# A change to a kernel

A Trainium2 kernel in Tile. Each change is traced through the code before it is run; then its result is given, and at the end why.

## The inputs

From the reference program:

~~~python
D_MODEL = 1024
BATCH = 1
SEQ = 256
DEPTH = 2
GRID_W = 64
MEM_LEN = 256
HEAD_DIM = 64
Q_BLOCK = 128
ROPE_THETA = 10000.0
LN_EPS = 1e-5
RMS_EPS = 1e-6
NA_HEADS = 4
NA_ROWS = 8
NA_COLS = 16
GQA_HEADS = 8
GQA_KV_HEADS = 2
GQA_GROUP = GQA_HEADS // GQA_KV_HEADS
MLA_HEADS = 4
MLA_Q_RANK = 256
MLA_KV_RANK = 128
MLA_NOPE = 64
MLA_ROPE = 32
MLA_V = 64
N_BRANCH = 3
A_WIDTH = NA_HEADS * HEAD_DIM
B_WIDTH = GQA_HEADS * HEAD_DIM
C_WIDTH = MLA_HEADS * MLA_V
IN_SPLITS = (A_WIDTH, A_WIDTH, A_WIDTH,
             B_WIDTH, GQA_KV_HEADS * HEAD_DIM, GQA_KV_HEADS * HEAD_DIM,
             MLA_Q_RANK, MLA_KV_RANK, MLA_ROPE,
             N_BRANCH * D_MODEL)
IN_COLS = sum(IN_SPLITS)
MEM_HEADS = 4
MEM_HEAD_DIM = D_MODEL // MEM_HEADS
D_FF = ((8 * D_MODEL // 3 + 127) // 128) * 128
N_EXPERTS = 8
TOP_K = 2
N_DENSE = (DEPTH + 1) // 2
N_MOE = DEPTH // 2
ALPHA = (2 * DEPTH) ** 0.25
BETA = (8 * DEPTH) ** -0.25
kernel_name = 'hybrid_natten_gqa_mla_moe_encoder'
~~~

The reference program's inputs, by name, type and shape:

~~~text
x: float32 [1, 256, 1024]
mem: float32 [1, 256, 1024]
emb_ln_g: float32 [1024]
emb_ln_b: float32 [1024]
w_in: float32 [2, 1024, 5024]
na_rpb: float32 [2, 4, 15, 31]
gqa_q_norm: float32 [2, 64]
gqa_k_norm: float32 [2, 64]
mla_q_norm: float32 [2, 256]
mla_kv_norm: float32 [2, 128]
mla_w_uq: float32 [2, 256, 384]
mla_w_ukv: float32 [2, 128, 512]
w_proj_a: float32 [2, 256, 1024]
w_proj_b: float32 [2, 512, 1024]
w_proj_c: float32 [2, 256, 1024]
w_out: float32 [2, 1024, 1024]
mem_wq: float32 [2, 1024, 1024]
mem_wkv: float32 [2, 1024, 2048]
mem_wo: float32 [2, 1024, 1024]
ln_g: float32 [2, 3, 1024]
ln_b: float32 [2, 3, 1024]
ffn_w_gu: float32 [1, 1024, 5632]
ffn_w_down: float32 [1, 2816, 1024]
moe_router: float32 [1, 1024, 8]
moe_w_gu: float32 [1, 8, 1024, 5632]
moe_w_down: float32 [1, 8, 2816, 1024]
~~~

## The kernel

This version passes the check below. Parts that the changes do not touch are left out, as marked.

~~~python
from contextlib import ExitStack
import numpy as np
import concourse.bass as bass
import concourse.tile as tile
from concourse import mybir
FT = mybir.dt.float32
FR = mybir.dt.float32r
BF = mybir.dt.bfloat16
I32 = mybir.dt.int32
U32 = mybir.dt.uint32
AF = mybir.ActivationFunctionType
OP = mybir.AluOpType
AX = mybir.AxisListType
PSUM = bass.MemoryType.PSUM
DEPTH, S, D, M = 2, 256, 1024, 256
GRID_W = 64
NA_ROWS, NA_COLS = 8, 16
DFF, E = 2816, 8
ALPHA = float((2 * DEPTH) ** 0.25)
LN_EPS, RMS_EPS = 1e-5, 1e-6
NEG = -1.0e30
CAP = 128
class Pack:
    def __init__(self, name, K, chunks, groups):
        self.name, self.K, self.chunks, self.groups = name, K, chunks, groups
        self.off, o = {}, 0
        for c, (c0, cn) in enumerate(chunks):
            for g, (k0, kn) in enumerate(groups):
                self.off[c, g] = o
                o += 128 * kn * cn
        self.size = o
    def host(self, w, out):
        w3 = w.reshape(self.K // 128, 128, w.shape[1])
        for c, (c0, cn) in enumerate(self.chunks):
            for g, (k0, kn) in enumerate(self.groups):
                o = self.off[c, g]
                out[o:o + 128 * kn * cn].reshape(128, kn, cn)[:] = \
                    w3[k0:k0 + kn, :, c0:c0 + cn].transpose(1, 0, 2)
def cut(a, b, n):
    return [(i, min(n, b - i)) for i in range(a, b, n)]
ALL = [(0, 8)]
IN_ORDER = [(0, 512), (768, 1952), (512, 768), (1952, 5024)]
P_IN = Pack("w_in", D, cut(1024, 1536, 256) + cut(0, 512, 256) + cut(1952, 5024, 256), ALL)
P_TM = Pack("w_tm", D, [(512, 512), (1536, 416)], cut(0, 8, 4))
P_PROJ = Pack("w_proj", D, cut(0, 1024, 256), ALL)
P_OUT = Pack("w_out", D, cut(0, 1024, 512), cut(0, 8, 4))
P_Q = Pack("mem_wq", D, cut(0, 1024, 256), ALL)
P_K = Pack("mem_wk", D, cut(0, 1024, 256), ALL)
P_V = Pack("mem_wv", D, cut(1024, 2048, 512), cut(0, 8, 4))
P_O = Pack("mem_wo", D, cut(0, 1024, 512), cut(0, 8, 4))
P_FU = Pack("ffn_gu", D, [x for j in range(0, DFF, 256) for x in ((j, 256), (DFF + j, 256))], ALL)
GUC = [x for j in range(6) for x in ((j * 512, min(512, DFF - j * 512)),
                                     (DFF + j * 512, min(512, DFF - j * 512)))]
P_GU = Pack("gu", D, GUC, cut(0, 8, 4))
P_FD = Pack("ffn_dn", DFF, cut(0, 1024, 512), [(0, 2)] + cut(2, 22, 4))
P_DN = Pack("dn", DFF, cut(0, 1024, 512), cut(0, 22, 4))
MIX = [P_IN, P_TM, P_PROJ, P_OUT, P_Q, P_K, P_V, P_O]
def _rope(seq, rot):
    t = np.arange(seq)
    row = (t // GRID_W).astype(np.float32)
    col = (t % GRID_W).astype(np.float32)
    n = rot // 4
    inv = (10000.0 ** (-np.arange(n, dtype=np.float32) / np.float32(n))).astype(np.float32)
    ang = np.concatenate([row[:, None] * inv, col[:, None] * inv], axis=-1).astype(np.float32)
    c, s = np.cos(ang), np.sin(ang)
    cc = np.concatenate([c, c], 1).astype(np.float32)
    ss = np.concatenate([-s, s], 1).astype(np.float32)
    return np.ascontiguousarray(np.stack([cc, ss], 1).reshape(2, 128, 2, rot).transpose(1, 0, 2, 3))
def _bias(rpb):
    t = np.arange(S)
    r, c = t // GRID_W, t % GRID_W
    c0 = np.clip(c - NA_COLS // 2, 0, GRID_W - NA_COLS)
    inside = (c[None, :] >= c0[:, None]) & (c[None, :] < c0[:, None] + NA_COLS)
    dr = r[None, :] - r[:, None] + NA_ROWS - 1
    dc = np.clip(c[None, :] - c[:, None] + NA_COLS - 1, 0, 2 * NA_COLS - 2)
    out = np.full((DEPTH, 4, S, S), NEG, np.float32)
    out[:, :, inside] = rpb[:, :, dr[inside], dc[inside]]
    return np.ascontiguousarray(out.reshape(DEPTH, 4, 2, 128, S).transpose(0, 1, 3, 2, 4))
# ... lines 79 to 122 left out
def bcast(ap, off, n):
    return bass.AP(tensor=ap.tensor, offset=ap.offset + off, ap=[[0, 128], [1, n]])
def f32(ap):
    return ap.bitcast(FT)
class K:
    def __init__(self, ctx, tc, I, out):
        self.tc, self.nc, self.I, self.out = tc, tc.nc, I, out
        nc = self.nc
        P = lambda **kw: ctx.enter_context(tc.tile_pool(**kw))
        self.const = P(name="const", bufs=1)
        self.wp = P(name="wp", bufs=3)
        self.hl = None
        self.tp = P(name="tp", bufs=1)
        self.nT = 0
        self.xp = P(name="xp", bufs=2)
        self.sm = P(name="sm", bufs=4)
        self.mm = P(name="mm", bufs=3, space=PSUM)
        self.ps = P(name="ps", bufs=2, space=PSUM)
        c = self.const
        self.idn = c.tile([128, 128], FT, name="idn")
        nc.sync.dma_start(self.idn, I["eye"])
        self.half = c.tile([128, 1], FT, name="half")
        nc.vector.memset(self.half, -0.5)
        self.raws = [(self.wp, "raw")]
        self.cuts = 2
        self.piece = (1024, 6)
        self.base = {}
        o = 0
        for l in range(DEPTH):
            for p in MIX:
                self.base[p.name, l] = o
                o += p.size
    def unit(self, src, base, pk, c, g, blocks=False):
        nc = self.nc
        cn, (k0, kn) = pk.chunks[c][1], pk.groups[g]
        n = kn * cn
        pool, tag = self.raws[0]
        self.raws.append(self.raws.pop(0))
        raw = pool.tile([128, kn, cn], FT, name="raw", tag=tag, bufs=3 if pool is self.wp else 1)
        nc.sync.dma_start(raw.rearrange("p k c -> p (k c)"),
                          bass.AP(tensor=src.tensor, offset=src.offset + base + pk.off[c, g], ap=[[n, 128], [1, n]]))
        kp = kn if blocks else self.piece[0] // cn
        out = []
        for a, b in [(0, c) for c in range(cn // 128)] if blocks else [(k, 0) for k in range(0, kn, kp)]:
            ks = slice(a, min(kn, a + kp))
            cs = slice(b * 128, b * 128 + 128) if blocks else slice(0, cn)
            shape = [128, ks.stop - a, cs.stop - cs.start]
            hi, lo = (self.hl.tile(shape, FR, name=z, tag=z, bufs=self.piece[1]) for z in ("hi", "lo"))
            nc.scalar.activation(hi, raw[:, ks, cs], AF.Copy)
            m = -(-shape[1] // self.cuts)
            for k in range(0, shape[1], m):
                kk = slice(k, min(k + m, shape[1]))
                nc.vector.tensor_tensor(lo[:, kk], raw[:, a:][:, kk, cs], f32(hi[:, kk]), op=OP.subtract)
            out.append((k0 + a, shape[1], hi, lo))
        return out
    def chunk(self, src, base, pk, c, blocks=False):
        return [u for g in range(len(pk.groups)) for u in self.unit(src, base, pk, c, g, blocks)]
    def mix(self, pk, l, c, blocks=False):
        return self.chunk(self.I["wm"], self.base[pk.name, l], pk, c, blocks)
    def mm3(self, out, a, b, first, last, **kw):
        t = self.nc.tensor
        t.matmul(out, a[0], b[0], start=first, stop=False, **kw)
        t.matmul(out, a[0], b[1], start=False, stop=False, **kw)
        t.matmul(out, a[1], b[0], start=False, stop=last, **kw)
    def tm(self, ps, xT, units, t0, KT=8, first=True):
        for k0, kn, hi, lo in units:
            for k in range(kn):
                kk = k0 + k
                self.mm3(ps, [x[:, kk, t0:t0 + 128] for x in xT], (hi[:, k], lo[:, k]),
                         first and kk == 0, kk == KT - 1)
    def fm(self, ps, xT, unit, ks=range(8)):
        k0, kn, hi, lo = unit
        for k in ks:
            self.mm3(ps, (hi[:, k], lo[:, k]), [x[:, k, :] for x in xT], k == ks[0], k == ks[-1])
    def split(self, src, hi, lo, scale=None):
        nc = self.nc
        if scale is None:
            nc.scalar.activation(hi, src, AF.Copy)
            nc.vector.tensor_tensor(lo, src, f32(hi), op=OP.subtract)
        else:
            nc.scalar.activation(hi, src, AF.Copy, scale=scale)
            nc.vector.scalar_tensor_tensor(lo, src, scale, f32(hi), op0=OP.mult, op1=OP.subtract)
    def T8(self, name, move=1):
        self.nT += move
        return [self.tp.tile([128, 8, S], FR, name=name + s, tag=f"T{self.nT % 2}{s}") for s in "hl"]
    def load_ln(self, i):
        gb = self.wp.tile([128, 2, 2, D // 2], FT, name="gb", tag="raw")
        for h in range(2):
            self.nc.sync.dma_start(gb[:, h].rearrange("p a d -> p (a d)"), bcast(self.I["lnv"], (2 * i + h) * D, D))
        return gb
    def rsqrt(self, out, v, n):
        self.nc.gpsimd.tensor_tensor(out, v, self.half.to_broadcast([128, n]), op=OP.pow)
    def stats(self, y, t, i):
        if t == i == 0:
            self.st = [self.sm.tile([128, 2, 6], FT, name="st") for _ in range(2)]
        self.nc.vector.bn_stats(self.st[t][:, i], y[:, t, i * 512:(i + 1) * 512])
    def ln(self, y, t, gb, out, then=None):
        nc = self.nc
        ag = self.sm.tile([128, 2], FT, name="ag")
        nc.vector.bn_aggr(ag, self.st[t])
        rs = self.sm.tile([128, 2], FT, name="rs")
        nc.vector.tensor_scalar(rs[:, 1:2], ag[:, 1:2], LN_EPS, None, op0=OP.add)
        self.rsqrt(rs[:, 0:1], rs[:, 1:2], 1)
        for i in range(2):
            cs = slice(i * 512, i * 512 + 512)
            nc.vector.scalar_tensor_tensor(out[:, t, cs], y[:, t, cs], ag[:, 0:1], gb[:, i, 0],
                                           op0=OP.subtract, op1=OP.mult)
            nc.vector.scalar_tensor_tensor(out[:, t, cs], out[:, t, cs], rs[:, 0:1], gb[:, i, 1],
                                           op0=OP.mult, op1=OP.add)
            if then:
                then(i)
    def ln_all(self, y, i, gb=None):
# ... lines 235 to 237 left out
        for t in range(2):
            def transpose(j):
                p = self.ps.tile([128, 4, 128], FT, name="pt", tag="t")
                for b in range(4):
                    c = (4 * j + b) * 128
                    nc.tensor.transpose(p[:, b, :], y[:, t, c:c + 128], self.idn)
                self.split(p, *(z[:, 4 * j:4 * j + 4, t * 128:(t + 1) * 128] for z in xT))
            self.ln(y, t, gb, y, transpose)
        return xT
    def residual(self, units_of, xT, x):
        for i in range(2):
            u = units_of(i)
            for t in range(2):
                p = self.mm.tile([128, 512], FT, name="pm", tag="mm")
                self.tm(p, xT, u, t * 128)
                self.add(x, t, i, p)
    def add(self, x, t, i, p):
        a = x[:, t, i * 512:i * 512 + 512]
        self.nc.vector.scalar_tensor_tensor(a, a, ALPHA, p, op0=OP.mult, op1=OP.add)
        self.stats(x, t, i)
    def fm_unit(self, xT, u):
        p = self.mm.tile([128, 2, S], FT, name="pm", tag="mm")
        for b in range(2):
            self.fm(p[:, b], xT, u[b])
        return p
    def tm_unit(self, xT, u):
        p = self.mm.tile([128, 2, u[0][2].shape[2]], FT, name="pm", tag="mm")
        for t in range(2):
            self.tm(p[:, t], xT, u, t * 128)
        return p
    def scores(self, qs, ks):
        ps = [self.ps.tile([128, 2, S], FT, name="psc", tag="s") for _ in qs]
        n = len(qs[0])
        for t in range(2):
            for i in range(n):
                for a, b in ((0, 0), (0, 1), (1, 0)):
                    for p, q, k in zip(ps, qs, ks):
                        self.nc.tensor.matmul(p[:, t], q[i][a][:, t * 128:(t + 1) * 128], k[i][b],
                                              start=i + a + b == 0, stop=i == n - 1 and a == 1)
        return ps
    def softmax(self, pool, p, bias):
        nc = self.nc
        nm = self.sm.tile([128, 2], FT, name="nm")
        sm = self.sm.tile([128, 2], FT, name="sums")
        e = pool.tile([128, 2, S], FT, name="e", tag="e", bufs=4 if pool.name.startswith("mx") else 3)
        src = p
        if bias is not None:
            nc.vector.tensor_tensor(e, p, bias, op=OP.add)
            src = e
        nc.vector.tensor_reduce(nm, src, axis=AX.X, op=OP.max, negate=True)
        for t in range(2):
            nc.scalar.activation(e[:, t], src[:, t], AF.Exp, bias=nm[:, t:t + 1], accum_out=sm[:, t:t + 1])
        r = self.sm.tile([128, 2], FT, name="r")
# ... lines 291 to 294 left out
    def turned(self, pool, e):
        nc = self.nc
        pt = self.ps.tile([128, 2, S], FT, name="ptr", tag="t")
        for kt in range(2):
            for t in range(2):
                nc.tensor.transpose(pt[:, kt, t * 128:(t + 1) * 128], e[:, t, kt * 128:(kt + 1) * 128], self.idn)
        eT = [pool.tile([128, 2, S], FR, name="eT" + s, tag="eT" + s, bufs=2)
              for s in "hl"]
        self.split(pt, *eT)
        return eT
    def pair(self, pool, qs, ks, vs, biases, dst):
        ps = self.scores([[q] for q in qs], [[k] for k in ks])
        es = [self.softmax(pool, p, b) for p, b in zip(ps, biases)]
        eTs = [self.turned(pool, e) for e in es]
        o = self.ps.tile([64, 2, S], FT, name="pv", tag="o", bufs=1)
        for i in range(2):
            for kt in range(2):
                self.mm3(o[:, i], [z[:, kt] for z in vs[i]], [z[:, kt] for z in eTs[i]], kt == 0, kt == 1)
            self.split(o[:, i], *(z[i * 64:i * 64 + 64] for z in dst))
    def head_p(self, pool, q, k):
        return self.softmax(pool, self.scores([q], [k])[0], None)
    def head_out(self, pool, e, v, put):
        eT = self.turned(pool, e)
        for j in range(v[0].shape[2] // 128):
            o = self.ps.tile([128, S], FT, name="pv", tag="o", bufs=1)
            for kt in range(2):
                self.mm3(o, [z[:, kt, j * 128:j * 128 + 128] for z in v], [z[:, kt, :] for z in eT],
                         kt == 0, kt == 1)
            put(j, o)
    def rope(self, pool, out, x, tab, H, n):
        nc = self.nc
        h = n // 2
        cb = tab[:, 0, None, :].to_broadcast([128, H, n])
        t = pool.tile([128, H, n], FT, name="rt", tag="e", bufs=4)
        for a, b in ((0, h), (h, 0)):
            nc.vector.tensor_tensor(t[:, :, a:a + h], x[:, :, b:b + h],
                                    tab[:, 1, None, a:a + h].to_broadcast([128, H, h]), op=OP.mult)
        nc.vector.tensor_tensor(out, x, cb, op=OP.mult)
        nc.vector.tensor_tensor(out, out, t, op=OP.add)
    def qk(self, A, name):
        return [A.tile([128, 4, S], FR, name=name + z, tag="qk" + z, bufs=3) for z in "hl"]
    def mixer(self, l, x, xT):
        nc, tc, I = self.nc, self.tc, self.I
        with tc.tile_pool(name=f"mx{l}", bufs=1) as A:
            z2, z3 = (self.tp.tile([128, 2, n], FT, name="z" + s, tag=f"T{(self.nT + 1) % 2}{s}")
# ... lines 340 to 343 left out
            def gate(i, c):
                g = A.tile([128, 2, S], FT, name="g2", bufs=2) if i else gt[:, c]
                nc.scalar.activation(g, self.fm_unit(xT, self.mix(P_IN, l, 4 + 4 * i + c, True)), AF.Tanh, scale=0.5)
                gts[i, c] = g
            av = [A.tile([128, 2, 256], FR, name="av" + s) for s in "hl"]
            cv = [A.tile([128, 2, 4, 64], FR, name="cv" + s) for s in "hl"]
            bv = [A.tile([128, 2, 128], FR, name="bv" + s) for s in "hl"]
            with tc.tile_pool(name=f"mb{l}", bufs=1) as B:
# ... lines 352 to 357 left out
            gt = A.tile([128, 4, 2, S], FT, name="gt")
# ... lines 359 to 374 left out
            for j in range(2):
                bias = []
                for i in range(2):
                    bias.append(A.tile([128, 2, S], FT, name="bias", tag="bias", bufs=2))
# ... lines 379 to 390 left out
    def latent_w(self, l, A, B):
        nc, I = self.nc, self.I
        mg = B.tile([128, 3], FT, name="mg")
        nc.sync.dma_start(mg, I["mg"][l])
        raw = self.wp.tile([128, 2048], FT, name="raw", tag="raw")
# ... lines 396 to 398 left out
        uqs = A.tile([128, 2, 2, 384], FR, name="uqs", tag="gt")
# ... lines 400 to 402 left out
        ukvs = [A.tile([128, 512], FR, name="ukv" + s, tag="g2", bufs=2) for s in "hl"]
        self.split(ukv, *ukvs, scale=mg[:, 2:3])
        return uqs, ukvs
    def latent_in(self, l, xT, z, av):
        u = self.mix(P_TM, l, 1)
        for t in range(2):
            p = self.mm.tile([128, 512], FT, name="pm", tag="mm")
            self.tm(p[:, :416], xT, u, t * 128)
            self.nc.scalar.activation(z[:, t], p[:, :160], AF.Copy)
            self.split(p[:, 160:416], *(v[:, t] for v in av))
    def latent(self, l, z3, cv, uqs, ukvs, A, B):
        nc, I = self.nc, self.I
        tcc = B.tile([128, 2, 2, 32], FT, name="tcc")
        nc.sync.dma_start(tcc, I["rope_c"])
        kr = B.tile([128, 2, 1, 32], FT, name="kr")
        cq, ck = self.qk(A, "cq"), self.qk(A, "ck")
        for t in range(2):
            ts = slice(t * 128, t * 128 + 128)
            ss = self.sm.tile([128, 2], FT, name="ss")
            junk = A.tile([128, 256], FT, name="junk", tag="e", bufs=4)
# ... lines 423 to 426 left out
            rs = self.sm.tile([128, 2], FT, name="rs2")
            self.rsqrt(rs, ss, 2)
            p = self.ps.tile([128, 4, 128], FT, name="pt", tag="t")
            for j in range(3):
                nc.tensor.transpose(p[:, j, :], z3[j // 2][:, t, j % 2 * 128:j % 2 * 128 + 128], self.idn)
            cT = [A.tile([128, 3, 128], FR, name="cT" + s, tag="eT" + s, bufs=2) for s in "hl"]
            self.split(p[:, :3], *cT)
            zq = A.tile([128, 4, 96], FT, name="zq", tag="bias", bufs=2)
            kf = A.tile([128, 4, 96], FT, name="kf", tag="bias", bufs=2)
            p = self.ps.tile([128, 512], FT, name="pu", tag="s")
# ... lines 437 to 439 left out
            p = self.ps.tile([128, 4, 2, 64], FT, name="pu", tag="s")
            self.mm3(p.rearrange("p a b c -> p (a b c)"), [z[:, 2] for z in cT], ukvs, True, True)
            nc.scalar.activation(kf[:, :, :64], p[:, :, 0], AF.Copy, scale=rs[:, 1:2])
            nc.scalar.activation(cv[0][:, t], p[:, :, 1], AF.Copy, scale=rs[:, 1:2])
            nc.vector.scalar_tensor_tensor(cv[1][:, t], p[:, :, 1], rs[:, 1:2], f32(cv[0][:, t]),
                                           op0=OP.mult, op1=OP.subtract)
            self.rope(A, zq[:, :, 64:], zq[:, :, 64:], tcc[:, t], 4, 32)
            self.rope(A, kr[:, t], z3[1][:, t, None, 128:], tcc[:, t], 1, 32)
            nc.vector.tensor_copy(kf[:, :, 64:], kr[:, t].to_broadcast([128, 4, 32]))
            for src, dst in ((zq, cq), (kf, ck)):
                p = self.ps.tile([128, 4, 128], FT, name="pt", tag="t")
# ... lines 451 to 454 left out
    def grouped_in(self, l, xT, z2, bv):
        nc = self.nc
        u = self.mix(P_TM, l, 0)
        for t in range(2):
            p = self.mm.tile([128, 512], FT, name="pm", tag="mm")
            self.tm(p, xT, u, t * 128)
            nc.scalar.activation(z2[:, t, :512], p, AF.Copy)
        p = self.tm_unit(xT, self.mix(P_IN, l, 0))
        nc.scalar.activation(z2[:, :, 512:], p[:, :, :128], AF.Copy)
        self.split(p[:, :, 128:], *bv)
    def grouped(self, l, z2, A, B, between):
        nc, I = self.nc, self.I
        gt = A.tile([128, 2, 4, 64], FT, name="gqk", tag="bias", bufs=2)
# ... lines 468 to 470 left out
        tab = A.tile([128, 2, 2, 2, 64], FT, name="tab", tag="bias", bufs=2)
# ... lines 472 to 476 left out
        bk = [A.tile([128, 1, S], FR, name="bk" + s) for s in "hl"]
        for t in range(2):
            ts = slice(t * 128, t * 128 + 128)
            zt = z2[:, t].rearrange("p (h d) -> p h d", d=64)
            ss = self.sm.tile([128, 10], FT, name="ss10")
            for h0, h1 in ((0, 8), (8, 10)):
                junk = A.tile([128, h1 - h0, 64], FT, name="junk", tag="e", bufs=4)
                nc.scalar.activation(junk, zt[:, h0:h1], AF.Square)
                nc.vector.tensor_reduce(ss[:, h0:h1], junk, axis=AX.X, op=OP.add)
            nc.vector.tensor_scalar(ss[:, :8], ss[:, :8], 64 * RMS_EPS, None, op0=OP.add)
            nc.vector.tensor_scalar(ss[:, 8:], ss[:, 8:], 1.0 / 64, RMS_EPS, op0=OP.mult, op1=OP.add)
            rs = self.sm.tile([128, 10], FT, name="rs10")
            self.rsqrt(rs, ss, 10)
            qp = A.tile([128, 4, 2, 64], FT, name="qp", tag="e", bufs=4)
# ... lines 491 to 497 left out
            p = self.ps.tile([128, 4, 128], FT, name="pt", tag="t")
# ... lines 499 to 501 left out
            p = self.ps.tile([128, 4, 128], FT, name="pt", tag="t")
# ... lines 503 to 507 left out
    def merge(self, l, c, gt, yT, mT, A):
        nc = self.nc
        u = self.mix(P_PROJ, l, c, True)
        m = A.tile([128, 2, S], FT, name="m", tag="e", bufs=4)
        for i, ks in ((0, range(0, 2)), (1, range(4, 8)), (2, range(2, 4))):
            p = self.ps.tile([128, 2, S], FT, name="pp", tag="s")
            for b in range(2):
                self.fm(p[:, b], yT, u[b], ks)
            if i == 0:
                nc.vector.scalar_tensor_tensor(m, gt[i], 1.0, p, op0=OP.add, op1=OP.mult)
            else:
                t = A.tile([128, 2, S], FT, name="mt", tag="e", bufs=4)
                nc.vector.scalar_tensor_tensor(t, gt[i], 1.0, p, op0=OP.add, op1=OP.mult)
                nc.vector.tensor_tensor(m, m, t, op=OP.add)
        self.split(m, *(z[:, 2 * c:2 * c + 2] for z in mT), scale=0.5)
    def mem_in(self, A):
        raw = self.wp.tile([128, 8, M], FT, name="memr", tag="raw")
        self.nc.sync.dma_start(raw, self.I["memT"])
        self.mT = [A.tile([128, 8, M], FR, name="mem" + s) for s in "hl"]
        self.split(raw, *self.mT)
    def mem_keys(self, l, A, between):
        self.kT = [A.tile([128, 8, M], FR, name="mk" + s) for s in "hl"]
        for c in range(4):
            self.mem_k(l, c)
            if c == 0:
                r = between()
        return r
    def mem_k(self, l, c):
        self.split(self.fm_unit(self.mT, self.mix(P_K, l, c, True)), *(z[:, 2 * c:2 * c + 2] for z in self.kT))
    def mem_v(self, l, c):
        u = self.mix(P_V, l, c)
        for t in range(2):
            p = self.mm.tile([128, 512], FT, name="pm", tag="mm")
            self.tm(p, self.mT, u, t * 128)
            self.split(p, *(z[:, t, c * 512:c * 512 + 512] for z in self.v))
    def cross(self, l, x, A, keys):
        self.mem_in(A)
        self.v = [A.tile([128, 2, D], FR, name="mv" + s) for s in "hl"]
        norm = lambda: self.ln_all(x, 1 + 3 * l)
        if keys:
            xT, ahead = self.mem_keys(l, A, norm), 0
        else:
            xT, ahead = norm(), 1
            self.mem_v(l, 0)
# ... lines 552 to 555 left out
        def out(h, e):
            def put(j, o):
                self.split(o, *(z[:, 2 * h + j, :] for z in oT))
            self.head_out(A, e, [z[:, :, h * 256:h * 256 + 256] for z in self.v], put)
        before = None
        for h in range(4):
            e = self.head_p(A, [[z[:, 2 * h + i] for z in qT] for i in range(2)],
                            [[z[:, 2 * h + i] for z in self.kT] for i in range(2)])
            if h in ((0, 2), (1,))[ahead]:
                self.mem_v(l, ahead + ((0, 2), (1,))[ahead].index(h))
            if before:
                out(*before)
            before = (h, e)
        out(*before)
        self.residual(lambda c: self.mix(P_O, l, c), oT, x)
    def ffn(self, x, xT, A):
        nc, I = self.nc, self.I
        if True:
            hT = [A.tile([128, 22, S], FR, name="hT" + s, bufs=1) for s in "hl"]
            for j in range(11):
                sa = A.tile([128, 2, S], FT, name="sa")
                nc.scalar.activation(sa, self.fm_unit(xT, self.chunk(I["wf"], 0, P_FU, 2 * j, True)), AF.Silu)
                h = A.tile([128, 2, S], FT, name="h")
# ... lines 579 to 581 left out
            p = {(t, c): (self.ps if t else self.mm).tile([128, 512], FT, name="pd", tag="s" if t else "mm")
                 for t in range(2) for c in range(2)}
            for g in range(len(P_FD.groups)):
                u = [self.unit(I["wf"], P_FU.size, P_FD, c, g) for c in range(2)]
                for t in range(2):
                    for c in range(2):
                        self.tm(p[t, c], hT, u[c], t * 128, KT=22)
            for t in range(2):
                for c in range(2):
                    self.add(x, t, c, p[t, c])
    def route(self, x, xT, A, B):
        nc, I = self.nc, self.I
        wr = B.tile([128, 8, E], FT, name="wr", tag="hT")
        nc.sync.dma_start(wr, I["wr"])
        wrs = B.tile([128, 8, 2, E], FR, name="wrs", tag="st")
        self.split(wr, wrs[:, :, 0], wrs[:, :, 1])
        ji = B.tile([128, 128], I32, name="ji", tag="hT")
        nc.gpsimd.iota(ji, pattern=[[1, 128]], base=0, channel_multiplier=-1)
        before = B.tile([128, 128], BF, name="before", tag="h")
        nc.vector.tensor_scalar(before, ji, 0.0, None, op0=OP.is_gt)
        ones = B.tile([128, 128], BF, name="ones", tag="st")
        nc.vector.memset(ones, 1.0)
        io = A.tile([128, S], FT, name="io")
        nc.gpsimd.iota(io, pattern=[[1, S]], base=0, channel_multiplier=0, allow_small_or_imprecise_dtypes=True)
        self.io = io
        lt = B.tile([2 * E, S], FT, name="lt", tag="sl", bufs=1)
        sel = A.tile([128, 2, E], BF, name="sel")
        gate = A.tile([128, 2, E], FT, name="gate")
        for t in range(2):
            ts = slice(t * 128, t * 128 + 128)
            p = self.ps.tile([2 * E, 128], FT, name="plt", tag="o", bufs=1)
            for k in range(8):
                for i in range(2):
                    nc.tensor.matmul(p, wrs[:, k].rearrange("p a e -> p (a e)"), xT[i][:, k, ts],
                                     start=k == 0 and i == 0, stop=k == 7 and i == 1)
            nc.vector.tensor_copy(lt[:, ts], p)
            p = self.ps.tile([128, 2, E], FT, name="pr", tag="t")
            nc.tensor.transpose(p.rearrange("p a e -> p (a e)"), lt[:, t * 128:t * 128 + 128], self.idn[:16, :16])
            lg = self.sm.tile([128, 2, E], FT, name="lg")
            nc.vector.tensor_copy(lg[:, 0], p[:, 0])
            nc.vector.tensor_tensor(lg[:, 1], lg[:, 0], p[:, 1], op=OP.add)
            mx = self.sm.tile([128, 8], FT, name="mx")
            ix = self.sm.tile([128, 8], U32, name="ix")
            nc.vector.max(mx, lg[:, 1])
            nc.vector.max_index(ix, mx, lg[:, 1])
            fx = self.sm.tile([128, 8], FT, name="fx")
            nc.vector.tensor_copy(fx, ix)
            w = self.sm.tile([128, 4], FT, name="w")
            nc.vector.tensor_tensor(w[:, 0:1], mx[:, 1:2], mx[:, 0:1], op=OP.subtract)
            nc.scalar.activation(w[:, 1:2], w[:, 0:1], AF.Exp)
            nc.vector.tensor_scalar(w[:, 0:1], w[:, 1:2], 1.0, None, op0=OP.add)
            nc.vector.reciprocal(w[:, 2:3], w[:, 0:1])
            nc.vector.tensor_tensor(w[:, 3:4], w[:, 1:2], w[:, 2:3], op=OP.mult)
            oh = self.sm.tile([128, 2, E], FT, name="oh")
            for i in range(2):
                nc.vector.tensor_scalar(oh[:, i], io[:, :E], fx[:, i:i + 1], None, op0=OP.is_equal)
            nc.vector.tensor_tensor(sel[:, t], oh[:, 0], oh[:, 1], op=OP.add)
            nc.vector.tensor_scalar(gate[:, t], oh[:, 0], w[:, 2:3], None, op0=OP.mult)
            nc.vector.scalar_tensor_tensor(gate[:, t], oh[:, 1], w[:, 3:4], gate[:, t], op0=OP.mult, op1=OP.add)
        pos = A.tile([128, 2, E], FT, name="pos")
        for t in range(2):
            p = self.ps.tile([128, 2, E], FT, name="pr", tag="t")
            if t:
                nc.tensor.matmul(p[:, 0], ones, sel[:, 0], start=True, stop=False)
            nc.tensor.matmul(p[:, 0], before, sel[:, t], start=not t, stop=True)
            nc.vector.scalar_tensor_tensor(pos[:, t], p[:, 0], 1.0, sel[:, t], op0=OP.add, op1=OP.mult)
            nc.vector.tensor_scalar(pos[:, t], pos[:, t], -1.0, None, op0=OP.add)
        p = self.ps.tile([128, 2, E], FT, name="pr", tag="t")
        for t in range(2):
            nc.tensor.matmul(p[:, 0], ones, sel[:, t], start=not t, stop=bool(t))
        cnt = A.tile([128, E], FT, name="cnt")
        nc.vector.tensor_copy(cnt, p[:, 0])
        full = A.tile([128, E], I32, name="full")
        nc.vector.tensor_scalar(full, cnt, CAP / 2, None, op0=OP.is_gt)
        at = A.tile([128, E], I32, name="at")
        wide = A.tile([128, E], FT, name="wide")
        nc.vector.tensor_scalar(wide, cnt, CAP / 2, CAP / 2, op0=OP.is_gt, op1=OP.mult)
        nc.vector.tensor_scalar(at, wide, CAP / 2, None, op0=OP.add)
        self.full, self.at = ([nc.values_load(z[0:1, e:e + 1], engines=[g], min_val=lo, max_val=hi)
                               for e in range(E)]
                              for z, g, lo, hi in ((full, mybir.EngineType.PE, 0, 1),
                                                   (at, mybir.EngineType.DVE, CAP // 2, CAP)))
        most = A.tile([128, 1], FT, name="most")
        nc.vector.tensor_reduce(most, cnt, axis=AX.X, op=OP.max)
        self.over = A.tile([128, 1], I32, name="over")
        nc.vector.tensor_copy(self.over, most)
        pos2 = A.tile([128, 2, E], FT, name="pos2")
        less = A.tile([128, 2, E], FT, name="less")
        nc.vector.tensor_scalar(less[:, 0], cnt, CAP / 2, None, op0=OP.is_le)
        nc.vector.tensor_scalar(less[:, 1], less[:, 0], CAP / 2 + 1, None, op0=OP.mult)
        for t in range(2):
            nc.vector.tensor_tensor(pos2[:, t], pos[:, t], less[:, 0], op=OP.mult)
            nc.vector.tensor_tensor(pos2[:, t], pos2[:, t], less[:, 1], op=OP.add)
            nc.vector.tensor_tensor(pos2[:, t], pos2[:, t], sel[:, t], op=OP.mult)
            nc.vector.tensor_scalar(pos2[:, t], pos2[:, t], -1.0, None, op0=OP.add)
        self.pos2 = pos2
        fold = A.tile([128, E, CAP // 2], FR, name="fold")
# ... lines 679 to 681 left out
        gs = A.tile([128, 2, E, 2], FR, name="gs")
        self.split(gate, gs[:, :, :, 0], gs[:, :, :, 1])
        xs = [A.tile([128, 2, D], FR, name="xs" + s) for s in "hl"]
        for i in range(2):
            cs = slice(i * 512, i * 512 + 512)
            self.split(x[:, :, cs], *(z[:, :, cs] for z in xs))
        return pos, gs, xs
    def experts(self, c, pos, gs, xs, acc, A, early=()):
        down, self.later = None, []
        ahead = self.gather(c, 0, pos, xs, A)
        for e in range(E):
            if e % 2 == 0:
                pair = ahead
            one = dict(pair, c=c, e=e, i=e % 2, xe=pair["xg"][e % 2])
            self.places(c, e)
            for j in range(6):
                if e == 1 and j == 0:
                    self.raws = [z for z in self.raws if z not in early]
                hT = self.up(one, j, A)
                self.cuts = 1
                if down:
                    self.down(*down, gs, acc, A)
                down = (one, j, hT)
                if e % 2 and e < E - 1 and j == 1:
                    ahead = self.gather(c, e + 1, pos, xs, A)
        self.drain()
        self.down(*down, gs, acc, A)
        self.drain()
    def drain(self):
        while self.later:
            self.flush()
    def places(self, c, e):
        self.full_e, self.at_e = (1, CAP) if c else (self.full[e], self.at[e])
    def low(self, n=CAP):
        return slice(CAP, CAP + n) if isinstance(self.at_e, int) else bass.ds(self.at_e, n)
    def stream(self, ps, xs, u, first, last):
        nc = self.nc
        t = nc.tensor
        ks = [(xs(k0 + k), hi[:, k], lo[:, k]) for k0, kn, hi, lo in u for k in range(kn)]
        for n, (x, hi, lo) in enumerate(ks):
            t.matmul(ps, x[:, :CAP], hi, start=first and n == 0, stop=False)
        def third():
            for x, hi, lo in ks:
                t.matmul(ps, x[:, CAP:], hi, start=False, stop=False)
        if isinstance(self.full_e, int):
            third()
        else:
            for arm in self.tc.Switch({mybir.EngineType.PE: self.full_e}, 2):
                if arm:
                    third()
        for n, (x, hi, lo) in enumerate(ks):
            t.matmul(ps, x[:, :CAP], lo, start=False, stop=bool(last) and n == len(ks) - 1)
    def fold(self, ps, n, x, A, d):
        if x["c"]:
            return
        a = A.tile([128, 512], FR, name="low")
        self.put_off(d, lambda: self.nc.scalar.activation(a[64:, :n], ps[64:, :n], AF.Copy))
        self.put_off(d + 1, lambda: self.nc.tensor.matmul(
            ps[:64, :n], self.folds[64:, x["e"]], a[64:, :n], start=False, stop=True, skip_group_check=True))
    def gather(self, c, e, pos, xs, A):
        nc = self.nc
        sl = A.tile([128, 2, 2, CAP], FR, name="sl", bufs=1)
        for t in range(2):
            for i in range(2):
                nc.vector.tensor_scalar(sl[:, t, i], self.io[:, CAP * c:CAP * c + CAP], pos[:, t, e + i:e + i + 1],
                                        None, op0=OP.is_equal)
        xg = []
        for i in range(2):
            xg.append(self.tp.tile([128, 8, 2 * CAP], FR, name="xg", tag=self.xgs[0]))
            self.xgs.append(self.xgs.pop(0))
        p = [None, None]
        for k in range(8):
            for i in range(2):
                if k % 2 == 0:
                    p[i] = self.mm.tile([128, 2, 2 * CAP], FT, name="pg", tag="mm")
                for t in range(2):
                    nc.tensor.matmul(p[i][:, k % 2], xs[i][:, t, k * 128:k * 128 + 128],
                                     sl[:, t].rearrange("p a b -> p (a b)"), start=not t, stop=bool(t))
            if k % 2:
                for i in range(2):
                    cs = slice(i * CAP, i * CAP + CAP)
                    nc.scalar.activation(xg[i][:, k - 1:k + 1, :CAP], p[0][:, :, cs], AF.Copy)
                    self.places(c, e + i)
                    nc.vector.tensor_copy(xg[i][:, k - 1:k + 1, self.low()], p[1][:, :, cs])
        if c == 0:
            s2 = A.tile([128, 2, 2, CAP], FR, name="s2", bufs=1)
            for t in range(2):
                for i in range(2):
                    nc.vector.scalar_tensor_tensor(s2[:, t, i], self.io[:, :CAP], self.pos2[:, t, e + i:e + i + 1],
                                                   sl[:, t, i], op0=OP.is_equal, op1=OP.add)
            sl = s2
        st = A.tile([128, 2, S], FR, name="st")
        p = self.ps.tile([128, 2, S], FT, name="pst", tag="t")
        for i in range(2):
            for t in range(2):
                nc.tensor.transpose(p[:, i, t * 128:t * 128 + 128], f32(sl[:, t, i]), self.idn)
        nc.vector.tensor_copy(st, p)
        return dict(sl=sl, xg=xg, st=st)
    def up(self, x, j, A):
        nc, I = self.nc, self.I
        base = x["e"] * (P_GU.size + P_DN.size)
        n = P_GU.chunks[2 * j][1]
        nb = n // 128
        pg = self.mm.tile([128, 512], FT, name="pm", tag="mm")
        xs = lambda k: x["xe"][:, k]
        pa = self.mm.tile([128, 512], FT, name="pm", tag="mm")
        for p, ch in ((pg, 2 * j + 1), (pa, 2 * j)):
            for g in range(2):
                u = self.unit(I["we"], base, P_GU, ch, g)
                self.flush()
                self.places(x["c"], x["e"])
                self.stream(p[:, :n], xs, u, g == 0, g == 1)
        hT = A.tile([128, 4, 2 * CAP], FR, name="hT")
        h = A.tile([128, 512], FT, name="h")
        def half():
            nc.scalar.activation(h[:, :n], pa[:, :n], AF.Silu)
            nc.vector.tensor_tensor(h[:, :n], h[:, :n], pg[:, :n], op=OP.mult)
        def rest():
            p = self.ps.tile([128, 4, 128], FT, name="pht", tag="t")
            for b in range(nb):
                nc.tensor.transpose(p[:, b], h[:, b * 128:b * 128 + 128], self.idn)
            self.places(x["c"], x["e"])
            hi, half = hT[:, :nb], CAP // 2
            nc.scalar.activation(hi[:, :, :CAP], p[:, :nb], AF.Copy)
            for to, cs in ((slice(3 * half, 2 * CAP), slice(half, CAP)), (self.low(half), slice(0, half))):
                nc.vector.tensor_tensor(hi[:, :, to], p[:, :nb, cs], f32(hi[:, :, cs]), op=OP.subtract)
        self.fold(pg, n, x, A, 1)
        self.fold(pa, n, x, A, 2)
        self.put_off(4, half)
        self.put_off(5, rest)
        return hT
    def put_off(self, n, f):
        self.later.append((n, f))
    def flush(self):
        due = [f for n, f in self.later if n <= 1]
        self.later = [(n - 1, f) for n, f in self.later if n > 1]
        for f in due:
            f()
    def down(self, x, j, hT, gs, acc, A):
        nc, I = self.nc, self.I
        e, i = x["e"], x["i"]
        base = e * (P_GU.size + P_DN.size) + P_GU.size
        if j == 0:
            self.py = [self.ps.tile([128, 512], FT, name="py", tag="s") for _ in range(2)]
        for cc in range(2):
            u = self.unit(I["we"], base, P_DN, cc, j)
            self.flush()
            self.places(x["c"], e)
            self.stream(self.py[cc], lambda kk: hT[:, kk - 4 * j], u, j == 0, j == 5)
        if j == 0:
            p = self.ps.tile([128, 2], FT, name="pgt", tag="t")
            for t in range(2):
                nc.tensor.matmul(p, x["sl"][:, t, i], gs[:, t, e], start=not t, stop=bool(t))
            g2 = self.sm.tile([128, 2], FT, name="g2")
            nc.vector.tensor_copy(g2, p)
            self.g = self.sm.tile([128, 1], FT, name="g1")
            nc.vector.tensor_tensor(self.g, g2[:, 0:1], g2[:, 1:2], op=OP.add)
        if j == 5:
            self.put_off(1, lambda: self.scatter(x["st"], e, acc, A))
    def scatter(self, st, e, acc, A):
        nc = self.nc
        i = e % 2
        if i == 0:
            self.ys = [A.tile([128, 2, D], FR, name="ys" + s, tag="ys" + s, bufs=1) for s in "hl"]
        ys = self.ys
        for cc in range(2):
            self.split(self.py[cc], *(z[:, i, cc * 512:cc * 512 + 512] for z in ys), scale=self.g)
        def add():
            for t in range(2):
                for cc in range(2):
                    p = self.ps.tile([128, 512], FT, name="psct", tag="t")
                    for k in range(2):
                        for z in range(2):
                            nc.tensor.matmul(p, st[:, k, t * 128:t * 128 + 128], ys[z][:, k, cc * 512:cc * 512 + 512],
                                             start=k + z == 0, stop=k + z == 2)
                    a = acc[:, t, cc * 512:cc * 512 + 512]
                    nc.vector.tensor_tensor(a, a, p, op=OP.add)
                    if e == E - 1:
                        self.stats(acc, t, cc)
        if i:
            self.put_off(1, add)
    def finish(self, acc, A, name):
        o = self.tp.tile([128, 2, D], FT, name="o" + name, tag=self.xgs[0])
        gb = self.load_ln(3 * DEPTH)
        for t in range(2):
            def store(i):
                cs = slice(i * 512, i * 512 + 512)
                self.nc.sync.dma_start(self.out[t * 128:(t + 1) * 128, cs], o[:, t, cs])
            self.ln(acc, t, gb, o, store)
    def moe(self, x, xT):
        nc, tc = self.nc, self.tc
        with tc.tile_pool(name="moec", bufs=1) as C, tc.tile_pool(name="hl1", bufs=1) as self.hl:
            self.piece = (2048, 4)
            acc = x
            with tc.tile_pool(name="moe0", bufs=2) as A:
                pos, gs, xs = self.route(x, xT, C, A)
                nc.scalar.activation(acc, x, AF.Copy, scale=ALPHA)
                T = [f"T{(self.nT + i) % 2}{s}" for i in range(2) for s in "hl"]
                self.xgs = T[:3]
                early = [(self.tp, T[2])] + [(A, "ys" + s) for s in "hl"]
                self.raws = [(self.wp, "raw")] * 3 + [(A, f"raw{i}") for i in range(2)] + [(self.tp, T[3])] + early
                self.experts(0, pos, gs, xs, acc, A, early)
                self.raws = [(self.wp, "raw")]
                self.finish(acc, A, "a")
            over = nc.values_load(self.over[0:1, 0:1], min_val=0, max_val=S)
            with tc.If(over > CAP):
                with tc.tile_pool(name="moe1", bufs=2) as A:
                    self.experts(1, pos, gs, xs, acc, A)
                    self.finish(acc, A, "b")
    def run(self):
        nc, tc, I = self.nc, self.tc, self.I
        x = self.xp.tile([128, 2, D], FT, name="x", bufs=1)
# ... lines 894 to 900 left out
        with ExitStack() as ctx:
            self.hl = ctx.enter_context(tc.tile_pool(name="hl", bufs=1))
            for l in range(DEPTH):
                self.mixer(l, x, xT)
                with tc.tile_pool(name=f"cr{l}", bufs=1) as A:
                    self.cross(l, x, A, l == 0)
                if l % 2 == 0:
                    B = ctx.enter_context(tc.tile_pool(name="mk", bufs=1))
                    with tc.tile_pool(name="ff", bufs=2) as A:
                        with tc.tile_pool(name="mt", bufs=1) as C:
                            self.mem_in(C)
                            xT = self.mem_keys(l + 1, B, lambda: self.ln_all(x, 2 + 3 * l))
                        self.ffn(x, xT, A)
                    xT = self.ln_all(x, 3 + 3 * l)
                else:
                    xT = self.ln_all(x, 2 + 3 * l)
                    ctx.close()
                    self.moe(x, xT)
def build(tc, I, out):
    with ExitStack() as ctx:
        K(ctx, tc, I, out).run()
def kernel(**inputs):
    import concourse.bacc as bacc
    from concourse.bass_utils import run_bass_kernel_spmd
    nc = bacc.Bacc("TRN2", target_bir_lowering=False, num_devices=1)
    arrays = {f"in_{k}": v for k, v in lay_out(inputs).items()}
    I = {k[3:]: nc.dram_tensor(k, v.shape, mybir.dt.from_np(v.dtype), kind="ExternalInput").ap()
         for k, v in arrays.items()}
    out = nc.dram_tensor("out", (S, D), FT, kind="ExternalOutput").ap()
    with tile.TileContext(nc) as tc:
        build(tc, I, out)
    r = run_bass_kernel_spmd(nc, [arrays], core_ids=[0])
    return np.asarray(r.results[0]["out"]).reshape(1, S, D)
~~~

## The check

Each version is built for the chip and then run in the instruction-level simulator with its race detector on. The run must end, and the outputs must be finite and agree with the reference within bounds. A version can fail by a data race, a semaphore race, a deadlock, NaN or inf, wrong values, a read of memory that it has not written, or a refusal by the build. The simulator fills memory that was never written with NaN and refuses most reads of bytes that still belong to an earlier tile. Tile gives a tile its slot at its first write; tiles of one tag take their slots in the order in which the code first writes them, while other ready work may be reordered; a deadlock over slots is found when the kernel is built. The race detector takes semaphore waits and drains, with what follows from them, as order. Queue order serves between TensorE's matmuls and transposes, except in the row-tile case below; on another engine it does not order a compute instruction's write after an earlier compute instruction's read, whatever the distance. It also counts as data races, when nothing orders them, two engines on one PSUM bank and 32-partition quadrant, reads included; two matmuls from different row tiles of one tiling mode into one bank and quadrant; and two Pool instructions in which different Q7 cores both read or both write the same 16 partitions, the cores being counted from each operand's start partition. A wait on an engine's compute instruction covers its earlier compute instructions. Most reads of SBUF or PSUM bytes last written under another tensor's name are refused, padding included.

## Change 1, to the kernel above

~~~diff
--- before.py
+++ after.py
@@ -146,6 +146,7 @@
         self.raws = [(self.wp, "raw")]
         self.cuts = 2
         self.piece = (1024, 6)
+        self.behind = {}
         self.base = {}
         o = 0
         for l in range(DEPTH):
@@ -168,11 +169,12 @@
             cs = slice(b * 128, b * 128 + 128) if blocks else slice(0, cn)
             shape = [128, ks.stop - a, cs.stop - cs.start]
             hi, lo = (self.hl.tile(shape, FR, name=z, tag=z, bufs=self.piece[1]) for z in ("hi", "lo"))
-            nc.scalar.activation(hi, raw[:, ks, cs], AF.Copy)
+            self.behind["ACT"] = nc.scalar.activation(hi, raw[:, ks, cs], AF.Copy).ins
             m = -(-shape[1] // self.cuts)
             for k in range(0, shape[1], m):
                 kk = slice(k, min(k + m, shape[1]))
-                nc.vector.tensor_tensor(lo[:, kk], raw[:, a:][:, kk, cs], f32(hi[:, kk]), op=OP.subtract)
+                self.behind["DVE"] = nc.vector.tensor_tensor(lo[:, kk], raw[:, a:][:, kk, cs], f32(hi[:, kk]),
+                                                             op=OP.subtract).ins
             out.append((k0 + a, shape[1], hi, lo))
         return out
     def chunk(self, src, base, pk, c, blocks=False):
@@ -597,7 +599,7 @@
         self.split(wr, wrs[:, :, 0], wrs[:, :, 1])
         ji = B.tile([128, 128], I32, name="ji", tag="hT")
         nc.gpsimd.iota(ji, pattern=[[1, 128]], base=0, channel_multiplier=-1)
-        before = B.tile([128, 128], BF, name="before", tag="h")
+        before = B.tile([128, 128], BF, name="before", tag="h", bufs=1)
         nc.vector.tensor_scalar(before, ji, 0.0, None, op0=OP.is_gt)
         ones = B.tile([128, 128], BF, name="ones", tag="st")
         nc.vector.memset(ones, 1.0)
@@ -699,6 +701,8 @@
                     self.raws = [z for z in self.raws if z not in early]
                 hT = self.up(one, j, A)
                 self.cuts = 1
+                if e == 0 and j == 1:
+                    self.drain()
                 if down:
                     self.down(*down, gs, acc, A)
                 down = (one, j, hT)
@@ -708,6 +712,7 @@
         self.down(*down, gs, acc, A)
         self.drain()
     def drain(self):
+        self.behind = {}
         while self.later:
             self.flush()
     def places(self, c, e):
@@ -730,7 +735,8 @@
                 if arm:
                     third()
         for n, (x, hi, lo) in enumerate(ks):
-            t.matmul(ps, x[:, :CAP], lo, start=False, stop=bool(last) and n == len(ks) - 1)
+            i = t.matmul(ps, x[:, :CAP], lo, start=False, stop=bool(last) and n == len(ks) - 1)
+        self.behind["PE"] = i.ins
     def fold(self, ps, n, x, A, d):
         if x["c"]:
             return
@@ -792,14 +798,17 @@
                 self.places(x["c"], x["e"])
                 self.stream(p[:, :n], xs, u, g == 0, g == 1)
         hT = A.tile([128, 4, 2 * CAP], FR, name="hT")
-        h = A.tile([128, 512], FT, name="h")
+        h = A.tile([128, 512], FT, name="h", bufs=1)
+        hold = [None]
         def half():
             nc.scalar.activation(h[:, :n], pa[:, :n], AF.Silu)
             nc.vector.tensor_tensor(h[:, :n], h[:, :n], pg[:, :n], op=OP.mult)
-        def rest():
-            p = self.ps.tile([128, 4, 128], FT, name="pht", tag="t")
+        def turn():
+            p = hold[0] = self.ps.tile([128, 4, 128], FT, name="pht", tag="t")
             for b in range(nb):
                 nc.tensor.transpose(p[:, b], h[:, b * 128:b * 128 + 128], self.idn)
+        def parts():
+            p = hold[0]
             self.places(x["c"], x["e"])
             hi, half = hT[:, :nb], CAP // 2
             nc.scalar.activation(hi[:, :, :CAP], p[:, :nb], AF.Copy)
@@ -808,15 +817,20 @@
         self.fold(pg, n, x, A, 1)
         self.fold(pa, n, x, A, 2)
         self.put_off(4, half)
-        self.put_off(5, rest)
+        self.put_off(5, turn)
+        self.put_off(6, parts)
         return hT
     def put_off(self, n, f):
         self.later.append((n, f))
     def flush(self):
         due = [f for n, f in self.later if n <= 1]
         self.later = [(n - 1, f) for n, f in self.later if n > 1]
-        for f in due:
-            f()
+        with ExitStack() as ctx:
+            for i in self.behind.values() if due else ():
+                ctx.enter_context(self.tc.issue_after(i))
+            for f in due:
+                f()
+        self.behind = {}
     def down(self, x, j, hT, gs, acc, A):
         nc, I = self.nc, self.I
         e, i = x["e"], x["i"]
@@ -837,7 +851,7 @@
             self.g = self.sm.tile([128, 1], FT, name="g1")
             nc.vector.tensor_tensor(self.g, g2[:, 0:1], g2[:, 1:2], op=OP.add)
         if j == 5:
-            self.put_off(1, lambda: self.scatter(x["st"], e, acc, A))
+            self.put_off(2, lambda: self.scatter(x["st"], e, acc, A))
     def scatter(self, st, e, acc, A):
         nc = self.nc
         i = e % 2
@@ -859,7 +873,7 @@
                     if e == E - 1:
                         self.stats(acc, t, cc)
         if i:
-            self.put_off(1, add)
+            self.put_off(2, add)
     def finish(self, acc, A, name):
         o = self.tp.tile([128, 2, D], FT, name="o" + name, tag=self.xgs[0])
         gb = self.load_ln(3 * DEPTH)
@@ -871,7 +885,7 @@
     def moe(self, x, xT):
         nc, tc = self.nc, self.tc
         with tc.tile_pool(name="moec", bufs=1) as C, tc.tile_pool(name="hl1", bufs=1) as self.hl:
-            self.piece = (2048, 4)
+            self.piece = (2048, 3)
             acc = x
             with tc.tile_pool(name="moe0", bufs=2) as A:
                 pos, gs, xs = self.route(x, xT, C, A)
@@ -879,7 +893,7 @@
                 T = [f"T{(self.nT + i) % 2}{s}" for i in range(2) for s in "hl"]
                 self.xgs = T[:3]
                 early = [(self.tp, T[2])] + [(A, "ys" + s) for s in "hl"]
-                self.raws = [(self.wp, "raw")] * 3 + [(A, f"raw{i}") for i in range(2)] + [(self.tp, T[3])] + early
+                self.raws = [(self.wp, "raw")] * 3 + [(A, f"raw{i}") for i in range(4)] + [(self.tp, T[3])] + early
                 self.experts(0, pos, gs, xs, acc, A, early)
                 self.raws = [(self.wp, "raw")]
                 self.finish(acc, A, "a")
~~~

### Trace

**Step 1. Inventory, in diff order.**
- `__init__`: adds the dict `self.behind`.
- `unit`: records the last ACT split and the last DVE subtraction.
- `route`: `before` (tag "h") gets `bufs=1`.
- `experts`: `drain()` after `up` at e=0, j=1.
- `drain`: clears `behind`.
- `stream`: records its last matmul as "PE".
- `up`: `h` gets one slot; `rest` becomes `turn` (delay 5) and `parts` (delay 6), with the PSUM tile carried in `hold`.
- `flush`: due work runs under `issue_after` edges, then `behind` is cleared.
- `down`/`scatter`: `scatter` and `add` delays go from 1 to 2.
- `moe`: hi/lo slots 4 to 3; A tags raw0..raw3 instead of raw0..raw1.

**Step 2. Ordinary flush count.** A step makes six flushes: four in `up`, two in `down`. Entries made at the end of `up(s)` run as follows. Down flush 1 copies pg. Flush 2 folds pg and copies pa. Next `up`, unit u0 folds pa; u1 runs `half`; u2 runs `turn`; u3 runs `parts`. Then `down(s)` streams `hT`. Its writer `parts` is traced first, so each read of `hT` has a writer under that name.

**Step 3. First trips.** Is `hT(0)` written before `down(0)` reads it? At j=0 `down` is None, so `up(1)` supplies flushes 1 to 4 only. `turn` and `parts` are left. Without more, `parts` would come at down's second flush, after the first stream. The line `if e == 0 and j == 1: self.drain()` comes before `if down:` and runs both. The list keeps its order: turn(0) with copy pg(1), then parts(0), later half(1), turn(1), parts(1). Both `hT` slots are filled before `down(0)`. From j=2 the count of step 2 holds. The same line serves c=1, where `fold` returns at once.

**Step 4. One slot for h.** `h(s)` is first written by `half` at u1 and last read by the transposes in `turn` at u2. `h(s+1)` is first written at u1 of the following `up`. In the drain, turn(0) is in the first flush and half(1) in the fourth. `before`, in the same tag with the same count, is last read in `route`. Lifetimes do not nest.

**Step 5. Tag "t", two banks.** `pht` lives from u2 to u3. `pgt` and the `pst` of each later gather are taken after `up`, when `parts` has run. At u3 of step (2,1) the due list is [parts, add], since parts was queued first; `pht` is read before the four `psct` tiles need both slots, and each of these is released by its own DVE add.

**Step 6. Scatter against py and g.** `down(e,5)` runs at step (e+1,0) and queues `scatter` at 2. At step (e+1,1) u0 lowers it to 1 and u1 runs it. `down(e+1,0)`, which rebinds `self.py` and `self.g`, comes after all four units. The old values are used in time. At the end, e=7: drain, down, drain; two flushes give scatter, two more give add, then `finish`. `while self.later` covers the longer delays, and `stats` of the last add precedes `self.ln`.

**Step 7. ys, st, sl.** `add` for pair 0 is traced at step (2,1) u3. The next `ys` is written by scatter(2) at (3,1) u1. The two `st` slots: pair 2's gather at (3,1) is later than that add. The s2 tile of pair 0 is last read in `down(1,0)`, before gather at (1,1) takes its slot. The raw tiles in the "ys" tags stop at e=1, j=0; scatter(0) comes at (1,1).

**Step 8. Can the new edges and three hi/lo slots deadlock at the start?** mm has three slots. In `up(1)`, pg0 and pa0 hold two and pg1 takes the third; pa1, first written by the stream of u2, waits for `half(0)`, traced at u3. The edges now put half(0) after hi and lo of u3. Each unit is one piece, as 2048 // 512 = 4. With three slots u3 takes u0's, freed by the stream into pg1, which is not blocked. `half` contains no PE instruction, so the recorded "PE" matmul of the blocked u2 stream adds nothing. half(0) can run and pa1 gets its slot.

**Step 9. The same at a gather.** At (1,1), pg and pa are live and gather needs two mm tiles; p[1] waits for `half`. `half` needs the pa fold (u0) and, by the edges, hi/lo of u1. The fold's PE edge goes to the last matmul of `down`'s second stream, traced before gather. The slots run down_a, down_b, u0, then u1 reuses down_a, whose stream writes `py` and precedes gather. Neither chain touches p[1] or the next pg. `half` was already traced beyond gather and a Switch in the earlier version, so the order needed across it is not new. The added predecessors are the two splits of u1, whose raw slots come from splits already done. No cycle closes.

**Step 10. Edges across blocks.** Recorded matmuls lie outside the Switch arms. Each flush and each drain clears `behind`; the last drain before `tc.If` leaves it empty. Records from mixer or ffn units are gone by the first flush, which has nothing due and enters no context. Every edge goes to an earlier traced instruction of the same engine. NoSync edges replace no wait, since Tile still tracks the data dependencies.

**Step 11. Dynamic offset.** `parts` calls `self.places(x["c"], x["e"])` before `self.low(half)`; after `flush`, both `up` and `down` call `places` again before `stream`. `hold` is local to each `up`, so `parts(s)` reads `pht(s)`.

**Step 12. PSUM banks and row tiles.** The fold matmul reads `a`, whose ACT copy waited for the stream, so it is ordered after that bank's writes. `half` then reads both banks behind waits. The Trainium skill's PSUM page makes any two engines collide on one bank and quadrant, reads included; the ACT and DVE reads of `pht` are ordered by Tile's same-bank serialization.

**Step 13. Space.** Raw adds 2 × 8192 = 16384 bytes. hi and lo each lose one 8192-byte slot, 16384 in all; `h` loses 2048. The net is 2048 bytes less. In moe1 the raw tags are not used, and hi/lo and `h` are smaller there too.

**Step 14. Left-out lines.** The unseen lines of `route` may use tags of pool B; the single changed tag "h" there has its visible user matched. No verdict rests on them.

**Step 15. Forecast.** No fault is found. The riskiest new access is down's read of `hT(0)`, closed by the added drain at e=0, j=1. Next is the slot chain of step 8, closed by u3 reusing the slot freed by u0's stream. A pass is expected, with residual doubt on the scheduler's handling of the edges.

Verdict before the run: it passes the check (chance of passing: 84 in 100).

### Result

The version passed the check. It also gave the right result on a Trainium2 chip.

## Why change 1 passed

A near version read memory that it had not written, or went out of bounds:

~~~text
RuntimeError: Attempt to read data for sbuf tensor hT_9616 (id: 1185) accessed memory that's potentially conflicting with
  - ji_9157 (line 600, 
~~~

From that version to this one:

~~~diff
--- before.py
+++ after.py
@@ -702,4 +702,6 @@
                 hT = self.up(one, j, A)
                 self.cuts = 1
+                if e == 0 and j == 1:
+                    self.drain()
                 if down:
                     self.down(*down, gs, acc, A)
~~~

The easiest break is the first `down`. `parts`, which writes `hT`, is queued with `put_off(6, parts)`, and `flush` runs what has reached 1. A normal step gives six flushes before the `down` that reads that `hT`: two in the preceding `down`, four in the next `up`. At e = 0, j = 0 `down` is None, so `up` at j = 1 supplies only four, enough for `half` (4) but not `turn` (5) or `parts` (6).

Without the two added lines, `down` would run `turn` at its first flush, then `self.stream(self.py[cc], lambda kk: hT[:, kk - 4 * j], ...)`, and `parts` only at its second flush. That stream reads `hT` before any write. The near version's message names `hT_9616` in conflict with `ji_9157`; `ji` is the tile of `route` with `tag="hT"` in the same pool, so its bytes were still there.

The rule comes from the check and the message: most reads of bytes that still belong to an earlier tile are refused, this one among them. `if e == 0 and j == 1:` with `self.drain()` stands before `if down:` and empties `later`, so both first `hT` tiles are written. From j = 2 each tile gets its writer in time: the j = 2 tile is due at the last flush of the j = 3 `up`, before its `down`.

The trace in hindsight. Step 3 decided it: it counted four flushes in the second `up`, found `turn` and `parts` left over, and placed `parts` after the first stream, which is the near version's failure. The result settles the doubts of steps 8 to 10 for this build: three `hi`/`lo` slots and the `issue_after` edges make no cycle. It also settles that the space of step 13 fits; the net there is 16384 − 16384 − 2048 = −2048 bytes. Step 14 rested in part on left-out lines of `route`. The c = 1 path runs only if `over > CAP`; whether the check's inputs took it is not printed.

To carry over. When deferred work is delayed by more flushes, count the flushes between queueing a tile's writer and its first reader in the first trips too, where a skipped call such as `down` supplies none.
